# A change to a kernel

A Trainium2 kernel in Tile. Each change is traced through the code before it is run; then its result is given, and at the end why.

## The inputs

From the reference program:

~~~python
D_MODEL = 1024
BATCH = 1
SEQ = 256
DEPTH = 2
CTX_LEN = 256
GRID_W = 64
HEAD_DIM = 64
N_Q_HEADS = 4
N_KV_HEADS = 2
Q_PER_KV = N_Q_HEADS // N_KV_HEADS
Q_W = N_Q_HEADS * HEAD_DIM
KV_W = N_KV_HEADS * HEAD_DIM
FOURIER_GROUPS = 4
FOURIER_GROUP_W = 64
F_W = FOURIER_GROUPS * FOURIER_GROUP_W
N_BRANCH = 4
BRANCH_W = 256
IN_W = 3 * (Q_W + 2 * KV_W) + F_W + N_BRANCH * D_MODEL
Q_BLOCK = 128
WINDOW = 128
NA_KH_MAX = 8
NA_KW = 16
ROPE_THETA = 10000.0
N_EXPERTS = 16
EXPERT_FF = 1024
EC_CAPACITY = 2
N_MOD = 6
DN_ALPHA = (2 * DEPTH) ** 0.25
DN_BETA = (8 * DEPTH) ** -0.25
LN_EPS = 1e-6
RMS_EPS = 1e-6
NEG_INF = -1e30
kernel_name = "hybrid_gated_mixers_ec_moe_dit"
_drawn_inputs = setup_inputs
def setup_inputs(seed: int = 0) -> dict:
    key = jax.random.key(seed)
    ks = jax.random.split(key, 22)
    L, D, E, F = DEPTH, D_MODEL, N_EXPERTS, EXPERT_FF
    def nrm(k, shape, s):
        return jax.random.normal(k, shape, jnp.float32) * s
    return {
        "x": nrm(ks[0], (BATCH, SEQ, D), 1.0),
        "c": nrm(ks[1], (BATCH, D), 1.0),
        "ctx": nrm(ks[2], (BATCH, CTX_LEN, D), 1.0),
        "c_ctx": nrm(ks[3], (D,), 1.0),
        "w_mod": nrm(ks[4], (L, D, N_MOD * D), 0.5 * D ** -0.5),
        "b_mod": nrm(ks[5], (L, N_MOD * D), 0.02),
        "w_in": nrm(ks[6], (L, D, IN_W), D ** -0.5),
        "qk_gain": 1.0 + nrm(ks[7], (L, 2, HEAD_DIM), 0.1),
        "sink_logit": nrm(ks[8], (L, N_Q_HEADS), 0.5),
        "na_rpb": nrm(ks[9], (L, N_Q_HEADS, 2 * NA_KH_MAX - 1, 2 * NA_KW - 1), 0.5),
        "w_branch": nrm(ks[10], (L, N_BRANCH, BRANCH_W, D), DN_BETA * BRANCH_W ** -0.5),
        "w_out": nrm(ks[11], (L, D, D), DN_BETA * D ** -0.5),
        "ln1_g": 1.0 + nrm(ks[12], (L, D), 0.1),
        "ln1_b": nrm(ks[13], (L, D), 0.02),
        "w_router": nrm(ks[14], (L, D, E), D ** -0.5),
        "w_gate": nrm(ks[15], (L, E, D, F), D ** -0.5),
        "w_up": nrm(ks[16], (L, E, D, F), D ** -0.5),
        "w_down": nrm(ks[17], (L, E, F, D), DN_BETA * F ** -0.5),
        "ln2_g": 1.0 + nrm(ks[18], (L, D), 0.1),
        "ln2_b": nrm(ks[19], (L, D), 0.02),
    }
def setup_inputs(seed=0):
    import zlib
    import numpy as np
    out = dict(_drawn_inputs(seed))
    spreads = {}
    factors = {'ctx': 8.0,
     'c_ctx': 4.642,
     'b_mod': 8.0,
     'qk_gain': 8.0,
     'sink_logit': 171.72,
     'na_rpb': 8.0}
    for name, (base, spread) in spreads.items():
        noise = np.random.default_rng([zlib.crc32(name.encode()), seed]).standard_normal(out[name].shape)
        drawn = base * np.exp(spread * noise) if base else spread * noise
        out[name] = __import__('jax').numpy.asarray(drawn.astype(out[name].dtype))
    for name, factor in factors.items():
        out[name] = (out[name] * factor).astype(out[name].dtype)
    return out
~~~

## The kernel

This version passes the check below. Parts that the changes do not touch are left out, as marked.

~~~python
import math
from collections import deque
from contextlib import ExitStack
import concourse.bass as bass
import concourse.tile as tile
from concourse import mybir
from concourse._compat import with_exitstack
F32 = mybir.dt.float32
F32R = mybir.dt.float32r
AF = mybir.ActivationFunctionType
OP = mybir.AluOpType
AX = mybir.AxisListType.X
PSUM = bass.MemoryType.PSUM
D = 1024
S = 256
L = 2
NE = 16
CAP = 32
FF = 1024
NA = 2 * 8 - 1
NB = 2 * 16 - 1
ALPHA = (2 * L) ** 0.25
EPS = 1e-6
GATE0 = 1792
MIX = {"a": (0, 512), "f": (512, 256), "c": (768, 512), "d": (1280, 512)}
BR = {"a": 0, "f": 1, "c": 2, "d": 3}
# ... lines 27 to 33 stand in the diff
def constants():
    import numpy as np
    f4 = np.float32
    p = np.arange(128)
    blocks = {}
    tok = np.arange(S)
    ang = 2 * np.pi * ((tok[:, None] * tok[None, :]) % S) / S
    cs = np.concatenate([np.cos(ang), np.sin(ang)], 1)
    blocks["cs"] = cs.reshape(2, 128, 512).transpose(1, 0, 2).reshape(128, 1024)
    ch = np.arange(64)
# ... lines 44 to 46 left out
    for g in range(2):
        s = slice(g * 64, g * 64 + 64)
        cc[s, s] = np.cos(a64) * norm
        sc[s, s] = -np.sin(a64) * norm
    blocks["cc"], blocks["sc"] = cc, sc
    inv = f4(10000.0) ** (-np.arange(0, 32, 2, dtype=f4) / f4(32))
    cos, sin = np.zeros((S, 64)), np.zeros((S, 64))
    for half, pos in enumerate((tok // 64, tok % 64)):
        a = (pos.astype(f4)[:, None] * inv).astype(np.float64)
        cos[:, half * 32:half * 32 + 32] = np.concatenate([np.cos(a), np.cos(a)], 1)
# ... lines 57 to 64 stand in the diff
    ok = (kc[None, :] >= c0[:128, None]) & (kc[None, :] < c0[:128, None] + 16)
    blocks["nam"] = np.where(ok, 0.0, -1e30)
# ... lines 67 to 72 stand in the diff
    return out, np.eye(128, dtype=f4)
@with_exitstack
def trunk(ctx: ExitStack, tc: tile.TileContext, x, c, ctx_in, c_ctx, w_mod, b_mod, w_in, qk_gain,
          sink_logit, na_rpb, w_branch, w_out, ln1_g, ln1_b, w_router, w_gate, w_up, w_down,
          ln2_g, ln2_b, consts, ident_in, out):
    nc = tc.nc
    V, A, G, T = nc.vector, nc.scalar, nc.gpsimd, nc.tensor
    ctx.enter_context(tc.manual_schedule(engines={mybir.EngineType.SP, mybir.EngineType.Pool}))
# ... lines 81 to 93 stand in the diff
        return pool.tile(shape, dt, name="st", tag="st", bufs=12)
    def ps_mm(shape=(128, 512)):
        return psum.tile(list(shape), F32, name="mm", tag="mm", bufs=4)
    def ps_t(shape=(128, 512)):
        return psum.tile(list(shape), F32, name="pt", tag="pt", bufs=2)
    def ps_s():
        return psum.tile([128, 2, 512], F32, name="ps", tag="ps", bufs=1)
    def bcast_row(ap, n):
        return bass.AP(tensor=ap.tensor, offset=ap.offset, ap=[[0, 128], [1, n]])
    ident = one.tile([128, 128], F32, name="ident")
    A.dma_start(ident, ident_in)
    csrc = one.tile([16, 128], F32, name="csrc")
# ... lines 106 to 111 stand in the diff
    cs_t = const("cs").rearrange("p (t n) -> p t n", t=2)
    cos_t = const("cos").rearrange("p (t n) -> p t n", t=2)
    sin_t = const("sin").rearrange("p (t n) -> p t n", t=2)
    win_t = const("win").rearrange("p (t n) -> p t n", t=2)
    ones = one.tile([128, 128], F32, name="ones")
    V.memset(ones, 1.0)
    neg_half = one.tile([128, 8], F32, name="nhalf")
# ... lines 119 to 128 stand in the diff
    V.memset(affp, 0.0)
# ... lines 130 to 141 stand in the diff
    def silu_c():
        e = t2([16, 128])
        A.activation(e, csrc, AF.Exp, scale=-1.0)
        V.tensor_scalar(e, e, 1.0, None, op0=OP.add)
        V.reciprocal(e, e)
        V.tensor_mul(e, e, csrc)
        p = ps_t([128, 2, 8])
# ... lines 149 to 155 stand in the diff
            def go(t, hf=hf):
                nc.sync.dma_start(t, w_mod[l, hf * 512:hf * 512 + 512, ch * 512:ch * 512 + 512]
# ... lines 158 to 183 stand in the diff
        return modT[l][:, 2 * m + kt // 4, kt % 4, j:j + 1]
    gbc = {}
    def g_bcast(l, m, j):
# ... lines 187 to 197 stand in the diff
        c0, n = MIX[m]
        res = []
        if m == "f":
            def go(t):
                nc.sync.dma_start(t, w_in[l, :, c0:c0 + n].rearrange("(k p) n -> p k n", p=128))
            return [(("in", l, m, 0), [128, 8, 256], go)]
        for hf in range(2):
            def go(t, hf=hf):
# ... lines 206 to 209 left out
    def gate_raw(l, i, dp):
        c0 = GATE0 + i * D + dp * 256
# ... lines 212 to 218 left out
    def wo_raw(l, n, hf):
        def go(t):
            nc.sync.dma_start(t, w_out[l, hf * 512:hf * 512 + 512, n * 512:n * 512 + 512]
                              .rearrange("(k p) n -> p k n", p=128))
        return (("wo", l, n, hf), [128, 4, 512], go)
    def ex_raw(l, e, kind, q):
        w = {"g": w_gate, "u": w_up, "d": w_down}[kind]
        def go(t):
            nc.sync.dma_start(t, w[l, e, q * 256:q * 256 + 256, :].rearrange("(k p) n -> p k n", p=128))
        return (("ex", l, e, kind, q), [128, 2, D], go)
    events = []
# ... lines 230 to 240 stand in the diff
    def layer(l):
        last = l == L - 1
        NT = 2 if last else 4
        NTOK = NT * 128
        hs = st_.get("h")
        loc = {}
        def ut_alloc():
            loc["uh"] = [w8([128, 4, 512], F32R) for _ in range(2)]
            loc["ul"] = [w8([128, 4, 512], F32R) for _ in range(2)]
        def ut(kt):
# ... lines 251 to 257 left out
            A.activation(u[:, 256:512], p[:, 2:4].rearrange("p t n -> p (t n)"), AF.Identity,
                         scale=mod_scalar(l, 1, kt, 1), bias=mod_scalar(l, 0, kt, 1))
            hi, lo = loc["uh"][kt // 4][:, kt % 4], loc["ul"][kt // 4][:, kt % 4]
# ... lines 261 to 266 left out
        def small_loads():
            g6 = one.tile([128, 6, 64], F32, name="g6", tag="g6")
            gq = pool.tile([128, 2, 64], F32, name="gq", tag="gq")
            G.dma_start(gq, bass.AP(tensor=qk_gain.tensor, offset=qk_gain.offset + l * 128, ap=[[0, 128], [1, 128]]))
            V.tensor_copy(g6[:, 0:4], gq[:, 0:1].to_broadcast([128, 4, 64]))
            V.tensor_copy(g6[:, 4:6], gq[:, 1:2].to_broadcast([128, 2, 64]))
            loc["g6"] = g6
            snk = pool.tile([128, 2, 4], F32, name="snk", tag="snk")
# ... lines 275 to 296 stand in the diff
            nts = 4 if (not last or m != "f") else 2
            for t in range(nts):
                a = 256 if last and t >= 2 else 0
                if kp == 0:
                    acc[m, t] = ps_mm([128, n - a])
                p = acc[m, t]
                for kt in (2 * kp, 2 * kp + 1):
                    key = ("in", l, m, 0 if m == "f" else kt // 4)
                    hi, lo = split_done[key]
# ... lines 306 to 310 left out
                if kp == 3:
                    if m == "f":
                        if t == 0:
                            loc["g"] = b4([128, 4, 256])
                        A.activation(loc["g"][:, t], p, AF.Copy)
                    else:
                        xt = t2([128, 512])
                        A.activation(xt[:, a:512], p, AF.Copy)
# ... lines 319 to 325 stand in the diff
            cb = cos_t[:, t].unsqueeze(1).to_broadcast([128, nh, 64])
            s4 = src.rearrange("p h (f b d) -> p h f b d", f=2, b=2)
            b4_ = b.rearrange("p h (f b d) -> p h f b d", f=2, b=2)
            sn = sin_t[:, t].rearrange("p (f b d) -> p f b d", f=2, b=2)
            for blk in range(2):
                V.tensor_tensor(b4_[:, :, :, blk], s4[:, :, :, 1 - blk],
                                sn[:, :, blk].unsqueeze(1).to_broadcast([128, nh, 2, 16]), op=OP.mult)
            V.tensor_tensor(dst, src, cb, op=OP.mult)
            return b
        def post_vec(m, t):
# ... lines 336 to 344 left out
            src = xv
            if m == "a":
# ... lines 347 to 355 left out
                src = xn
# ... lines 357 to 368 left out
        def post_tr(m, t):
# ... lines 370 to 375 left out
            if has_q:
                A.activation(qT[:, :, t * 128:t * 128 + 128], p[:, 0:2], AF.Copy)
            V.tensor_copy(kT[:, :, t * 128:t * 128 + 128], p[:, 2:4])
        br = {}
        def br_alloc(m):
            br[BR[m]] = b4([128, 2, 512])
        def scores(m, u):
# ... lines 383 to 389 stand in the diff
                    q0 = hh * 64
                    T.matmul(s[:, hh], qT[q0:q0 + 64, kv, t * 128:t * 128 + 128], kT[q0:q0 + 64, kv, 0:512],
                             start=True, stop=True)
# ... lines 393 to 403 stand in the diff
                                    op=OP.add)
                sv = s
                snk = loc["snk"][:, :, 2 * kv:2 * kv + 2]
            else:
                _, t = u
                for kv in range(2):
# ... lines 410 to 428 left out
            else:
                dst = nm[:, 0:ng] if ng == 2 else nm[:, 0:4].rearrange("p (h k) -> p h k", h=2)
# ... lines 431 to 435 left out
            if m == "c":
# ... lines 437 to 439 left out
                V.tensor_tensor(ev_, nv_, sk, op=OP.add)
                A.activation(es[:, 0:ng], es[:, 0:ng], AF.Exp)
                V.tensor_tensor(rs[:, 0:ng], rs[:, 0:ng], es[:, 0:ng], op=OP.add)
            V.reciprocal(rs[:, 0:ng], rs[:, 0:ng])
            for n, (hh, a, b, _h) in enumerate(groups):
                V.tensor_scalar(P[:, hh, a:b], P[:, hh, a:b], rs[:, n:n + 1], None, op0=OP.mult)
            loc["P", m, u] = P
# ... lines 447 to 453 stand in the diff
                        kt = 2 * a + k2
                        for hh in range(2):
                            T.transpose(p[:, k2, hh], P[:, hh, kt * 128:kt * 128 + 128], ident)
# ... lines 457 to 463 stand in the diff
                        for hh in range(2):
                            a = kv * 256 + kt * 128
                            T.transpose(p[:, kv, hh], P[:, hh, a:a + 128], ident)
                    dst = pt[:, kt]
                    (A.activation(dst, p, AF.Copy) if kt else V.tensor_copy(dst, p))
            loc["pt", m, u] = pt
        def pv(m, u):
            pt = loc["pt", m, u]
            b = br[BR[m]]
            if u[0] == "lat":
                _, t, kv = u
# ... lines 475 to 480 left out
            else:
                _, t = u
# ... lines 483 to 510 left out
        mg = {}
        def gate_mm(i, dt):
            hi, lo = split_done["gate", l, i, dt // 2]
# ... lines 514 to 520 left out
            loc["gp"] = p
        def prod_mm(i, dt):
            wb = RAW["wb", l, i]
            p = ps_mm([128, NTOK])
            for k in range(2):
                T.matmul(p, wb[:, k, dt * 128:dt * 128 + 128], br[i][:, k, 0:NTOK], start=k == 0, stop=k == 1)
# ... lines 527 to 541 stand in the diff
            hi, lo = w8([128, 4, 512], F32R), w8([128, 4, 512], F32R)
            loc["mh", hf], loc["ml", hf] = hi, lo
# ... lines 544 to 551 stand in the diff
                h = b4([128, D])
                src = (x[0] if t < 2 else ctx_in[0])
                nc.sync.dma_start(h, src[(t % 2) * 128:(t % 2) * 128 + 128, :])
# ... lines 555 to 561 stand in the diff
        def y_mm(n, t):
            p = ps_mm()
            k = 0
            for kt in range(8):
                hi, lo = split_done["wo", l, n, kt // 4]
# ... lines 567 to 590 left out
        NS = NT // 2
        def router():
# ... lines 593 to 606 left out
            nm, e, sm = st([128, 4]), t2([128, 4, NE]), st([128, 4])
# ... lines 608 to 617 left out
        def choose():
# ... lines 619 to 629 left out
            for t in range(2):
                T.transpose(p[:, t], cur[:, t * 128:t * 128 + 128], ident[0:64, 0:64])
            mk = t2([128, 2, 64])
            V.tensor_copy(mk, p)
            p = ps_t([128, 2, 64])
            T.matmul(p[:, 0], const("tri"), mk[:, 0], start=True, stop=True)
            T.matmul(p[:, 1], ones, mk[:, 0], start=True, stop=False)
# ... lines 637 to 643 stand in the diff
                                    mk[:, t, s * 32:s * 32 + NE].unsqueeze(2).to_broadcast([128, NE, 32]),
                                    const("iota").unsqueeze(1).to_broadcast([128, NE, 32]), op=OP.is_equal)
# ... lines 646 to 652 stand in the diff
                    kt = 2 * k2 + q
                    for s in range(NS):
                        for t in range(2):
                            T.matmul(p[:, q, s], st_["h"][2 * s + t][:, kt * 128:kt * 128 + 128],
                                     loc["oh"][t][:, 4 * gr:4 * gr + 4, s * 32:s * 32 + 32],
                                     start=t == 0, stop=t == 1)
# ... lines 659 to 665 stand in the diff
                        else:
                            V.tensor_scalar(dst, p[:, q, s], mod_scalar(l, 4, kt, s), mod_scalar(l, 3, kt, s),
# ... lines 668 to 711 stand in the diff
                T.transpose(p[:, q], a[:, q * 128:q * 128 + 128], ident)
            hT = t2([128, 4, 128])
            A.activation(hT, p, AF.Copy)
            pd = ps_mm()
            for f in range(8):
                w = RAW["ex", l, e, "d", f // 2]
                fh, q = f // 4, f % 4
# ... lines 719 to 791 stand in the diff
            V.tensor_tensor(m, m, g, op=OP.mult)
            V.scalar_tensor_tensor(h, h, ALPHA, m, op0=OP.mult, op1=OP.add)
            bn = st([128, 2, 6])
            for n in range(2):
                V.bn_stats(bn[:, n], h[:, n * 512:n * 512 + 512])
            ln_apply(t, "ln2", bn)
            if last:
# ... lines 799 to 831 left out
        if l == 0:
            def start():
                silu_c()
                load_bias(0)
            ev(start)
# ... lines 837 to 843 stand in the diff
            ev(lambda kt=kt: ut(kt))
        modq = deque()
        if l == 0:
            for ch in range(4, 12):
                modq.append((0, ch))
            for ch in range(12):
                modq.append((1, ch))
        ms = ["a", "f", "c", "d"]
        raws = []
        for m in ms:
            raws += [(m, r) for r in in_raw(l, m)]
        seq = []
        for m in ms:
# ... lines 857 to 864 stand in the diff
            for r in rs:
                hf = r[0][3]
                order[(m, 2 * hf)] = r
        keys = list(order)
        nxt = 0
        for n, (m, kp) in enumerate(seq):
            while nxt < len(keys) and seq.index(keys[nxt]) <= n + 1:
                r = order[keys[nxt]]
                split_ev(r[0], r)
# ... lines 874 to 879 stand in the diff
                    def al():
                        br_alloc("f")
                    f_(al)
                    for s in range(NS):
                        f_(lambda s=s: fourier_a(s))
                        f_(lambda s=s: fourier_b(s), mark=("br", 1) if s == NS - 1 else None)
                else:
                    for t in range(4):
                        ev(lambda m=m, t=t: post_vec(m, t))
                        f_(lambda m=m, t=t: post_tr(m, t))
                    attn_fill(m)
            run_fill(2)
            if modq and n % 2 == 1 and n > 1:
# ... lines 893 to 900 stand in the diff
        pend = [None]
        for n, (i, dp) in enumerate(tiles):
            if dp == 0:
                until(("br", i))
                ev(lambda: None, [wb_raw(l, i)])
            for d2 in range(2):
                dt = dp * 2 + d2
                def unit(i=i, dt=dt):
                    gate_mm(i, dt)
                    pp = prod_mm(i, dt)
# ... lines 911 to 913 left out
                if d2 == 0 and n + 1 < len(tiles):
                    r = gate_raw(l, *tiles[n + 1])
                    split_ev(r[0], r)
                ev(unit)
                run_fill(1 if len(fill) < 20 else 2)
            if modq and n % 1 == 0:
                for _ in range(2 if len(modq) > 16 - n else 1):
                    if not modq:
                        break
# ... lines 923 to 930 stand in the diff
            gate_post(*pend[0])
        if l == 0:
            ev(lambda: None, [(("hre",), None, lambda _: reload_h())])
        ev(last_gate)
        def prep():
            for j in range(NS):
# ... lines 937 to 940 left out
        for hf in range(2):
# ... lines 942 to 944 left out
        for n in range(2):
            for t in range(NT):
                def unit(n=n, t=t):
                    p = y_mm(n, t)
                    prev, yp[0] = yp[0], (n, t, p)
                    if prev:
                        y_post(*prev)
                        if prev[0] == 1:
                            ln_apply(prev[1], "ln1", loc["bn", prev[1]])
# ... lines 954 to 960 stand in the diff
        ev(y_last)
        ev(router)
# ... lines 963 to 992 stand in the diff
    for t in range(4):
        h = b4([128, D])
        src = x[0] if t < 2 else ctx_in[0]
        nc.sync.dma_start(h, src[(t % 2) * 128:(t % 2) * 128 + 128, :])
        h0.append(h)
    st_["h"] = h0
    for l in range(L):
# ... lines 1000 to 1021 stand in the diff
_INS = ['x', 'c', 'ctx', 'c_ctx', 'w_mod', 'b_mod', 'w_in', 'qk_gain', 'sink_logit', 'na_rpb', 'w_branch',
        'w_out', 'ln1_g', 'ln1_b', 'w_router', 'w_gate', 'w_up', 'w_down', 'ln2_g', 'ln2_b']
_OUTS = [((1, 256, 1024), 'float32')]
def kernel(**inputs):
# ... lines 1026 to 1033 left out
    for name, a in [(n, _np.ascontiguousarray(inputs[n])) for n in _INS] + [("consts", tables), ("eye", eye)]:
        arrays[f"in_{name}_dram"] = a
        args.append(nc.dram_tensor(f"in_{name}_dram", a.shape, _mybir.dt.from_np(a.dtype), kind="ExternalInput").ap())
    for i, (shape, dtype) in enumerate(_OUTS):
        dt = _mybir.dt.from_np(_np.dtype(dtype))
        args.append(nc.dram_tensor(f"out_{i}_dram", shape, dt, kind="ExternalOutput").ap())
# ... lines 1040 to 1044 left out
~~~

## The check

Each version is built for the chip and then run in the instruction-level simulator with its race detector on. The run must end, and the outputs must be finite and agree with the reference within bounds. A version can fail by a data race, a semaphore race, a deadlock, NaN or inf, wrong values, a read of memory that it has not written, or a refusal by the build. The simulator fills memory that was never written with NaN and refuses most reads of bytes that still belong to an earlier tile. Tile gives a tile its slot at its first write; tiles of one tag take their slots in the order in which the code first writes them, while other ready work may be reordered; a deadlock over slots is found when the kernel is built.

## Change 1, to the kernel above

~~~diff
--- before.py
+++ after.py
@@ -27,7 +27,7 @@
 CONST_COLS = {}
 _o = 0
 for _n, _w in (("cs", 1024), ("cc", 128), ("sc", 128), ("cos", 128), ("sin", 128),
-               ("win", 512), ("nam", 64), ("tri", 128), ("flip", 128), ("iota", 32)):
+               ("win", 256), ("nam", 64), ("tri", 128), ("flip", 128), ("iota", 32), ("sel", 2)):
     CONST_COLS[_n] = (_o, _o + _w)
     _o += _w
 N_CONST = _o
@@ -57,8 +57,8 @@
         sin[:, half * 32:half * 32 + 32] = np.concatenate([-np.sin(a), np.sin(a)], 1)
     blocks["cos"] = cos.reshape(2, 128, 64).transpose(1, 0, 2).reshape(128, 128)
     blocks["sin"] = sin.reshape(2, 128, 64).transpose(1, 0, 2).reshape(128, 128)
-    win = np.where(np.abs(tok[:, None] - tok[None, :]) <= 128, 0.0, -1e30)
-    blocks["win"] = win.reshape(2, 128, S).transpose(1, 0, 2).reshape(128, 512)
+    lower = np.where(p[None, :] <= p[:, None], 0.0, -1e30)
+    blocks["win"] = np.concatenate([lower, lower.T], 1)
     col = tok % 64
     c0 = np.clip(col - 8, 0, 48)
     kc = np.arange(64)
@@ -67,6 +67,7 @@
     blocks["tri"] = (p[:, None] <= p[None, :]).astype(f4)
     blocks["flip"] = (p[:, None] // 64 * 64 + 63 - p[:, None] % 64 == p[None, :]).astype(f4)
     blocks["iota"] = np.broadcast_to(np.arange(1, 33), (128, 32))
+    blocks["sel"] = (p[:, None] % 32 == np.arange(2)[None, :]).astype(f4)
     out = np.empty((128, N_CONST), f4)
     for n, (a, b) in CONST_COLS.items():
         out[:, a:b] = blocks[n]
@@ -81,13 +82,14 @@
     one = ctx.enter_context(tc.tile_pool(name="one", bufs=1))
     pool = ctx.enter_context(tc.tile_pool(name="pool", bufs=1))
     psum = ctx.enter_context(tc.tile_pool(name="psum", bufs=1, space=PSUM))
-    N_RAW, N_W8, N_B4, N_T2 = 4, 8, 15, 8
+    N_RAW, N_W8, N_T2 = 4, 8, 7
+    N4 = {"b4": 10, "qk": 4, "p": 2, "pt": 2}
     def raw_t(shape):
         return pool.tile(shape, F32, name="raw", tag="raw", bufs=N_RAW)
     def w8(shape, dt=F32):
         return pool.tile(shape, dt, name="w8", tag="w8", bufs=N_W8)
-    def b4(shape, dt=F32):
-        return pool.tile(shape, dt, name="b4", tag="b4", bufs=N_B4)
+    def b4(shape, tag="b4"):
+        return pool.tile(shape, F32, name=tag, tag=tag, bufs=N4[tag])
     def t2(shape, dt=F32):
         return pool.tile(shape, dt, name="t2", tag="t2", bufs=N_T2)
     def st(shape, dt=F32):
@@ -106,6 +108,7 @@
     G.dma_start(csrc[0:8], c.rearrange("o (k p) -> (o k) p", p=128))
     G.dma_start(csrc[8:16], c_ctx.rearrange("(k p) -> k p", p=128))
     cst = one.tile([128, N_CONST], F32, name="cst")
+    A.dma_start(cst, consts)
     def const(n):
         a, b = CONST_COLS[n]
         return cst[:, a:b]
@@ -119,10 +122,8 @@
     V.memset(neg_half, -0.5)
     c_st = one.tile([128, 8, 32], F32, name="c_st")
     V.memset(c_st, 0.0)
-    brow, bT, modT = [], [], []
+    bT, modT = [], []
     for l in range(L):
-        brow.append(one.tile([128, 4, 128], F32, name=f"brow{l}"))
-        V.memset(brow[l], 0.0)
         bT.append(one.tile([128, 48], F32, name=f"bT{l}"))
         modT.append(one.tile([128, 12, 4, 2], F32, name=f"modT{l}"))
     affp = one.tile([128, 2, 2, 32], F32, name="affp")
@@ -130,12 +131,6 @@
     def load_bias(l):
         bsrc = t2([48, 128])
         G.dma_start(bsrc, b_mod[l].rearrange("(k p) -> k p", p=128))
-        for j in range(2):
-            for n, c0 in enumerate((4, 10)):
-                for g in range(4):
-                    G.dma_start(brow[l][g * 32 + j:g * 32 + j + 1, 2 * n:2 * n + 2, :],
-                                bass.AP(tensor=b_mod.tensor, offset=b_mod.offset + l * 6 * D + c0 * 512 + g * 128,
-                                        ap=[[1, 1], [512, 2], [1, 128]]))
         p = ps_t([128, 48])
         T.transpose(p, bsrc, ident[0:48, 0:48])
         V.tensor_copy(bT[l], p)
@@ -149,7 +144,6 @@
         T.transpose(p.rearrange("p j k -> p (j k)"), e, ident[0:16, 0:16])
         V.tensor_copy(c_st[:, :, 0:2].rearrange("p k j -> p j k"), p)
     RAW = {}
-    mrows = {}
     def mod_raw(l, ch):
         out_ = []
         for hf in range(2):
@@ -158,26 +152,23 @@
                                   .rearrange("(k p) n -> p k n", p=128))
             out_.append((("mod", l, ch, hf), [128, 4, 512], go))
         return out_
+    mrows = {}
     def mod_mm(l, ch):
-        p = ps_t([128, 128])
-        for kt in range(8):
-            w = RAW["mod", l, ch, kt // 4]
+        p = ps_t()
+        for r in range(2):
             for g in range(4):
-                T.matmul(p[g * 32:g * 32 + 32, :], c_st[:, kt, :], w[:, kt % 4, g * 128:g * 128 + 128],
-                         start=kt == 0, stop=kt == 7)
-        tag, n = ("grow", 8) if ch in (4, 5, 10, 11) else ("mrow", 2)
-        m = pool.tile([128, 128], F32, name=tag, tag=tag, bufs=n)
+                kt = 4 * r + g
+                T.matmul(p[g * 32:g * 32 + 32, :], c_st[:, kt, :], RAW["mod", l, ch, r][:, g, :],
+                         start=r == 0, stop=r == 1)
+        m = t2([128, 512])
         mrows[l, ch] = m
-        if ch in (4, 5, 10, 11):
-            V.tensor_add(m, p, brow[l][:, (0, 1)[ch % 2] + (2 if ch > 5 else 0), :])
-        else:
-            V.tensor_copy(m, p)
+        V.tensor_copy(m, p)
     def mod_tr(l, ch):
-        p = ps_t([128, 4, 32])
-        T.transpose(p.rearrange("p g j -> p (g j)"), mrows[l, ch], ident)
+        p = ps_t([128, 4, 2])
+        for g in range(4):
+            T.matmul(p[:, g], mrows[l, ch][:, g * 128:g * 128 + 128], const("sel"), start=True, stop=True)
         mt = modT[l][:, ch]
-        V.tensor_tensor(mt, p[:, :, 0:2],
-                        bT[l][:, ch * 4:ch * 4 + 4].unsqueeze(2).to_broadcast([128, 4, 2]), op=OP.add)
+        V.tensor_tensor(mt, p, bT[l][:, ch * 4:ch * 4 + 4].unsqueeze(2).to_broadcast([128, 4, 2]), op=OP.add)
         if ch in (2, 3, 8, 9):
             V.tensor_scalar(mt, mt, 1.0, None, op0=OP.add)
     def mod_scalar(l, m, kt, j):
@@ -187,11 +178,10 @@
         t = b4([128, D])
         gbc[l, m, j] = t
         for n in range(2):
-            row = mrows[l, 2 * m + n]
             p = ps_mm()
             for g in range(4):
-                q = g * 32 + j
-                T.matmul(p[:, g * 128:g * 128 + 128], ident[:, q:q + 1].to_broadcast([128, 128]), row,
+                T.matmul(p[:, g * 128:g * 128 + 128],
+                         modT[l][:, 2 * m + n, g, j:j + 1].to_broadcast([128, 128]), ident,
                          start=True, stop=True)
             A.activation(t[:, n * 512:n * 512 + 512], p, AF.Copy)
     def in_raw(l, m):
@@ -230,11 +220,17 @@
     def ev(fn, raws=(), lead=None):
         events.append((fn, list(raws)))
     split_done = {}
-    def split(key):
+    def after(ins, other):
+        tc.add_manual_dep(ins.ins, other.ins.name,
+                          mybir.DependencyInfo(mybir.DependencyClass.NoSync, mybir.DependencyReason.DATA),
+                          reason="slot order")
+    def split(key, behind=None):
         src = RAW[key]
         shape = [128, src.shape[1], src.shape[2]]
         hi, lo = w8(shape, F32R), w8(shape, F32R)
-        A.activation(hi, src, AF.Copy)
+        i = A.activation(hi, src, AF.Copy)
+        if behind is not None:
+            after(i, behind)
         V.tensor_tensor(lo, src, hi.bitcast(F32), op=OP.subtract)
         split_done[key] = (hi, lo)
     st_ = {}
@@ -275,22 +271,23 @@
             G.dma_start(snk[:, 0], bass.AP(tensor=sink_logit.tensor, offset=sink_logit.offset + l * 4, ap=[[0, 128], [1, 4]]))
             V.tensor_scalar(snk[:, 1], snk[:, 0], 8.0, None, op0=OP.mult)
             loc["snk"] = snk
-            tz = one.tile([128, 4, 6, 64], F32, name="tz", tag="tz")
-            for h2 in range(2):
-                rz = b4([128, 2, 6, 64])
-                for hf in range(2):
-                    for q in range(2):
-                        off = na_rpb.offset + (l * 4 + 2 * h2 + q) * NA * NB + (5 - hf) * NB - 48
-                        G.dma_start(rz[hf * 64:hf * 64 + 64, q],
-                                    bass.AP(tensor=na_rpb.tensor, offset=off, ap=[[1, 64], [NB, 6], [1, 64]]))
-                for q in range(2):
-                    p = ps_t([128, 384])
-                    T.matmul(p, const("flip"), rz[:, q].rearrange("p s k -> p (s k)"), start=True, stop=True)
-                    A.activation(tz[:, 2 * h2 + q].rearrange("p s k -> p (s k)"), p, AF.Copy, scale=8.0)
-            loc["tz"] = tz
             wr = one.tile([128, 8, NE], F32, name="wr", tag="wr")
             G.dma_start(wr, w_router[l].rearrange("(k p) e -> p k e", p=128))
             loc["wr"] = wr
+        def bias_table():
+            loc["tz"] = []
+            for h2 in range(2):
+                tz = b4([128, 2, 6, 64])
+                loc["tz"].append(tz)
+                for q in range(2):
+                    rz = t2([128, 6, 64])
+                    for hf in range(2):
+                        off = na_rpb.offset + (l * 4 + 2 * h2 + q) * NA * NB + (5 - hf) * NB - 48
+                        G.dma_start(rz[hf * 64:hf * 64 + 64],
+                                    bass.AP(tensor=na_rpb.tensor, offset=off, ap=[[1, 64], [NB, 6], [1, 64]]))
+                    p = ps_t([128, 384])
+                    T.matmul(p, const("flip"), rz.rearrange("p s k -> p (s k)"), start=True, stop=True)
+                    A.activation(tz[:, q].rearrange("p s k -> p (s k)"), p, AF.Copy, scale=8.0)
         acc = {}
         def proj_unit(m, kp):
             c0, n = MIX[m]
@@ -319,7 +316,7 @@
                         loc["x", m, t] = xt
         qk, vv = {}, {}
         def post_alloc(m):
-            qk[m] = (b4([128, 2, 512]), b4([128, 2, 512]))
+            qk[m] = (b4([128, 2, 512], "qk"), b4([128, 2, 512], "qk"))
             vv[m] = pool.tile([128, 4, 128], F32, name="v", tag="v", bufs=2)
         def rope(dst, src, t, nh):
             b = t2([128, 6, 64])[:, 0:nh]
@@ -383,7 +380,7 @@
             qT, kT = qk[m]
             s = ps_s()
             nm, rs = st([128, 8]), st([128, 8])
-            P = b4([128, 2, 512])
+            P = b4([128, 2, 512], "p")
             if u[0] == "lat":
                 _, t, kv = u
                 for hh in range(2):
@@ -393,11 +390,12 @@
                 groups = [(hh, 0, 512, 2 * kv + hh) for hh in range(2)]
                 ng = 2
                 if m == "c":
-                    V.tensor_tensor(s[:, :, 0:256], s[:, :, 0:256],
-                                    win_t[:, t].unsqueeze(1).to_broadcast([128, 2, 256]), op=OP.add)
+                    a = 128 * (1 - t)
+                    V.tensor_tensor(s[:, :, a:a + 128], s[:, :, a:a + 128],
+                                    win_t[:, t].unsqueeze(1).to_broadcast([128, 2, 128]), op=OP.add)
                 if m == "d":
                     a = (2 - 2 * t) * 64
-                    tzv = loc["tz"].rearrange("p h s k -> p h (s k)")[:, 2 * kv:2 * kv + 2, a:a + 256]
+                    tzv = loc["tz"][kv].rearrange("p h s k -> p h (s k)")[:, :, a:a + 256]
                     V.tensor_tensor(s[:, :, 0:256], s[:, :, 0:256], tzv, op=OP.add)
                     s4 = s[:, :, 0:256].rearrange("p h (r k) -> p h r k", k=64)
                     V.tensor_tensor(s4, s4, const("nam").unsqueeze(1).unsqueeze(1).to_broadcast([128, 2, 4, 64]),
@@ -447,7 +445,7 @@
         def p_tr(m, u):
             P = loc["P", m, u]
             if u[0] == "lat":
-                pt = b4([128, 4, 2, 128])
+                pt = b4([128, 4, 2, 128], "pt")
                 for a in range(2):
                     p = ps_t([128, 2, 2, 128])
                     for k2 in range(2):
@@ -457,7 +455,7 @@
                     dst = pt[:, 2 * a:2 * a + 2]
                     (A.activation(dst, p, AF.Copy) if a else V.tensor_copy(dst, p))
             else:
-                pt = b4([128, 2, 2, 2, 128])
+                pt = b4([128, 2, 2, 2, 128], "pt")
                 for kt in range(2):
                     p = ps_t([128, 2, 2, 128])
                     for kv in range(2):
@@ -527,15 +525,13 @@
             return p
         def gate_post(i, dt, gp, pp):
             e = t2([128, NTOK])
-            A.activation(e, gp, AF.Exp, scale=-1.0)
-            V.tensor_scalar(e, e, 1.0, None, op0=OP.add)
-            V.reciprocal(e, e)
+            A.activation(e, gp, AF.Tanh, scale=0.5)
             if i == 0:
                 if dt % 2 == 0:
                     mg[dt // 2] = b4([128, 2, 512])
-                V.tensor_tensor(mg[dt // 2][:, dt % 2, 0:NTOK], e, pp, op=OP.mult)
+                V.scalar_tensor_tensor(mg[dt // 2][:, dt % 2, 0:NTOK], e, 1.0, pp, op0=OP.add, op1=OP.mult)
             else:
-                V.tensor_tensor(e, e, pp, op=OP.mult)
+                V.scalar_tensor_tensor(e, e, 1.0, pp, op0=OP.add, op1=OP.mult)
                 m = mg[dt // 2][:, dt % 2, 0:NTOK]
                 G.tensor_tensor(m, m, e, op=OP.add)
         def merged_split(hf):
@@ -544,8 +540,10 @@
             for q in range(2):
                 src = mg[2 * hf + q][:, :, 0:NTOK]
                 h_, l_ = hi[:, 2 * q:2 * q + 2, 0:NTOK], lo[:, 2 * q:2 * q + 2, 0:NTOK]
-                A.activation(h_, src, AF.Copy)
-                V.tensor_tensor(l_, src, h_.bitcast(F32), op=OP.subtract)
+                A.activation(h_, src, AF.Copy, scale=0.5)
+                for k in range(2):
+                    loc["ms"] = V.scalar_tensor_tensor(l_[:, k], src[:, k], 0.5, h_[:, k].bitcast(F32),
+                                           op0=OP.mult, op1=OP.subtract)
         def reload_h():
             hs_ = []
             for t in range(4):
@@ -555,7 +553,8 @@
                 hs_.append(h)
             st_["h"] = hs_
         def ln_load(key, g_, b_):
-            t = (b4([128, D]), b4([128, D]))
+            tag = "b4" if key == "ln1" else "p"
+            t = (b4([128, D], tag), b4([128, D], tag))
             G.dma_start(t[0], bcast_row(g_[l], D))
             G.dma_start(t[1], bcast_row(b_[l], D))
             loc[key] = t
@@ -637,7 +636,7 @@
             T.matmul(p[:, 1], const("tri"), mk[:, 1], start=False, stop=True)
             V.tensor_tensor(mk, p, mk, op=OP.mult)
             W = 32 * NS
-            oh = [b4([128, NE, W]) for _ in range(2)]
+            oh = [b4([128, NE, W], "qk") for _ in range(2)]
             for t in range(2):
                 for s in range(NS):
                     V.tensor_tensor(oh[t][:, :, s * 32:s * 32 + 32],
@@ -646,7 +645,7 @@
             loc["oh"] = oh
         W = 32 * NS
         def gather(gr):
-            xs = w8([128, 8, 4, W])
+            xs = [b4([128, 4, 4, W], g) for g in ("p", "pt")]
             for k2 in range(4):
                 p = ps_mm([128, 2, NS, 4, 32])
                 for q in range(2):
@@ -659,7 +658,7 @@
                 for q in range(2):
                     kt = 2 * k2 + q
                     for s in range(NS):
-                        dst = xs[:, kt, :, s * 32:s * 32 + 32]
+                        dst = xs[kt // 4][:, kt % 4, :, s * 32:s * 32 + 32]
                         if (q + s) % 2:
                             A.activation(dst, p[:, q, s], AF.Identity, scale=mod_scalar(l, 4, kt, s),
                                          bias=mod_scalar(l, 3, kt, s))
@@ -668,44 +667,37 @@
                                             op0=OP.mult, op1=OP.add)
             loc["xs", gr] = xs
         def scat_mat(gr):
-            dup = 128 // W
-            ow = []
-            for t in range(2):
-                o = t2([128, 4, dup, W])
-                ow.append(o.rearrange("p e u c -> p e (u c)"))
-                for s in range(NS):
-                    oh = loc["oh"][t][:, 4 * gr:4 * gr + 4, s * 32:s * 32 + 32]
-                    af = affp[:, t, s, 4 * gr:4 * gr + 4]
-                    for u in range(dup):
-                        G.tensor_tensor(o[:, :, u, s * 32:s * 32 + 32], oh,
-                                        af.unsqueeze(2).to_broadcast([128, 4, 32]), op=OP.mult)
-            sm = [b4([128, 2, 2, 128]) for _ in range(2)]
-            for h in range(2):
-                p = ps_t([128, 2, 2, 128])
-                for q in range(2):
-                    for t in range(2):
-                        T.transpose(p[:, q, t], ow[t][:, 2 * h + q], ident)
-                A.activation(sm[h], p, AF.Copy)
+            ow = t2([128, NS, 2, 4, 32])
+            for s in range(NS):
+                for t in range(2):
+                    G.tensor_tensor(ow[:, s, t], loc["oh"][t][:, 4 * gr:4 * gr + 4, s * 32:s * 32 + 32],
+                                    affp[:, t, s, 4 * gr:4 * gr + 4].unsqueeze(2).to_broadcast([128, 4, 32]),
+                                    op=OP.mult)
+            p = ps_t([128, NS, 2, 128])
+            for s in range(NS):
+                for t in range(2):
+                    T.transpose(p[:, s, t], ow[:, s, t].rearrange("p e c -> p (e c)"), ident)
+            sm = pool.tile([128, NS, 2, 128], F32, name="sm", tag="sm", bufs=2)
+            A.activation(sm, p, AF.Copy)
             loc["sm", gr] = sm
+            loc["y", gr] = [b4([128, D], "qk") for _ in range(NS)]
         moe = {}
+        def swiglu(n, pg, pu):
+            a = t2([n, 512])
+            A.activation(a, pg, AF.Tanh, scale=0.5)
+            V.scalar_tensor_tensor(a, a, 1.0, pg, op0=OP.add, op1=OP.mult)
+            V.scalar_tensor_tensor(a, a, 0.5, pu, op0=OP.mult, op1=OP.mult)
+            return a
         def gu0(e):
             xs = loc["xs", e // 4]
             pg, pu = ps_mm(), ps_mm()
-            for q in range(4):
+            for kt in range(8):
                 for kind, p in (("g", pg), ("u", pu)):
-                    w = RAW["ex", l, e, kind, q]
-                    for k in range(2):
-                        kt = 2 * q + k
-                        for fh in range(2):
-                            T.matmul(p[fh * 64:fh * 64 + 64], xs[:, kt, e % 4], w[:, k, fh * 512:fh * 512 + 512],
-                                     start=kt == 0, stop=kt == 7)
-            a = t2([128, 512])
-            A.activation(a, pg, AF.Exp, scale=-1.0)
-            V.tensor_scalar(a, a, 1.0, None, op0=OP.add)
-            V.reciprocal(a, a)
-            V.tensor_tensor(a, a, pg, op=OP.mult)
-            V.tensor_tensor(a, a, pu, op=OP.mult)
-            return a
+                    w = RAW["ex", l, e, kind, kt // 2]
+                    for fh in range(2):
+                        T.matmul(p[fh * 64:fh * 64 + 64], xs[kt // 4][:, kt % 4, e % 4],
+                                 w[:, kt % 2, fh * 512:fh * 512 + 512], start=kt == 0, stop=kt == 7)
+            return swiglu(128, pg, pu)
         def down0(e, a):
             p = ps_t([128, 4, 128])
             for q in range(4):
@@ -719,73 +711,55 @@
                 for dh in range(2):
                     T.matmul(pd[dh * 64:dh * 64 + 64], hT[:, q, fh * 64:fh * 64 + 64],
                              w[:, f % 2, dh * 512:dh * 512 + 512], start=f == 0, stop=f == 7)
-            y = t2([128, 512])
-            A.activation(y, pd, AF.Copy)
-            return y
-        def scat0(e, y):
-            sm = loc["sm", e // 4][(e % 4) // 2]
-            for s in range(2):
-                for t in range(2):
-                    p = ps_s()
-                    for dh in range(2):
-                        r = dh * 64 + s * 32
-                        T.matmul(p[:, dh], sm[r:r + 32, e % 2, t], y[r:r + 32], start=True, stop=True)
-                    pv_ = p.rearrange("p a b -> p (a b)")
-                    if e == 0:
-                        moe[2 * s + t] = b4([128, D])
-                        V.tensor_copy(moe[2 * s + t], pv_)
-                    else:
-                        V.tensor_tensor(moe[2 * s + t], moe[2 * s + t], pv_, op=OP.add)
+            r = (e % 4) * 32
+            for dh in range(2):
+                for s in range(2):
+                    src = pd[dh * 64 + s * 32:dh * 64 + s * 32 + 32]
+                    dst = loc["y", e // 4][s][r:r + 32, dh * 512:dh * 512 + 512]
+                    (V.tensor_copy(dst, src) if s else A.activation(dst, src, AF.Copy))
         def gu1(e):
             xs = loc["xs", e // 4]
             p = ps_mm()
-            for q in range(4):
+            for kt in range(8):
                 for j, kind in enumerate(("g", "u")):
-                    w = RAW["ex", l, e, kind, q]
-                    for k in range(2):
-                        kt = 2 * q + k
-                        for fh in range(2):
-                            r = j * 64 + fh * 32
-                            T.matmul(p[r:r + 32], xs[:, kt, e % 4], w[:, k, fh * 512:fh * 512 + 512],
-                                     start=kt == 0, stop=kt == 7)
-            a = t2([64, 512])
-            A.activation(a, p[0:64], AF.Exp, scale=-1.0)
-            V.tensor_scalar(a, a, 1.0, None, op0=OP.add)
-            V.reciprocal(a, a)
-            V.tensor_tensor(a, a, p[0:64], op=OP.mult)
-            V.tensor_tensor(a, a, p[64:128], op=OP.mult)
-            return a
+                    w = RAW["ex", l, e, kind, kt // 2]
+                    for fh in range(2):
+                        r = j * 64 + fh * 32
+                        T.matmul(p[r:r + 32], xs[kt // 4][:, kt % 4, e % 4],
+                                 w[:, kt % 2, fh * 512:fh * 512 + 512], start=kt == 0, stop=kt == 7)
+            return swiglu(64, p[0:64], p[64:128])
         def down1(e, a):
             p = ps_t([128, 4, 64])
             for q in range(4):
                 T.transpose(p[:, q], a[:, q * 128:q * 128 + 128], ident[0:64, 0:64])
             hT = t2([128, 4, 64])
             A.activation(hT, p, AF.Copy)
-            pd = ps_mm()
-            for q in range(4):
-                for fh in range(2):
-                    f = fh * 4 + q
-                    w = RAW["ex", l, e, "d", f // 2]
+            pd = ps_mm([128, 256])
+            for f in range(8):
+                w = RAW["ex", l, e, "d", f // 2]
+                fh, q = f // 4, f % 4
+                for dq in range(4):
+                    T.matmul(pd[dq * 32:dq * 32 + 32], hT[:, q, fh * 32:fh * 32 + 32],
+                             w[:, f % 2, dq * 256:dq * 256 + 256], start=f == 0, stop=f == 7)
+            r = (e % 4) * 32
+            for dq in range(4):
+                dst = loc["y", e // 4][0][r:r + 32, dq * 256:dq * 256 + 256]
+                src = pd[dq * 32:dq * 32 + 32]
+                (V.tensor_copy(dst, src) if dq % 2 else A.activation(dst, src, AF.Copy))
+        def scat(gr):
+            for s in range(NS):
+                for t in range(2):
+                    p = ps_s()
                     for dh in range(2):
-                        r = dh * 64 + fh * 32
-                        T.matmul(pd[r:r + 32], hT[:, q, fh * 32:fh * 32 + 32],
-                                 w[:, f % 2, dh * 512:dh * 512 + 512], start=q == 0, stop=q == 3)
-            y = t2([128, 512])
-            A.activation(y, pd, AF.Copy)
-            return y
-        def scat1(e, y):
-            sm = loc["sm", e // 4][(e % 4) // 2]
-            for t in range(2):
-                p = ps_s()
-                for dh in range(2):
-                    r = dh * 64
-                    T.matmul(p[:, dh], sm[r:r + 64, e % 2, t], y[r:r + 64], start=True, stop=True)
-                pv_ = p.rearrange("p a b -> p (a b)")
-                if e == 0:
-                    moe[t] = b4([128, D])
-                    V.tensor_copy(moe[t], pv_)
-                else:
-                    V.tensor_tensor(moe[t], moe[t], pv_, op=OP.add)
+                        T.matmul(p[:, dh], loc["sm", gr][:, s, t], loc["y", gr][s][:, dh * 512:dh * 512 + 512],
+                                 start=True, stop=True)
+                    pv_ = p.rearrange("p a b -> p (a b)")
+                    k = 2 * s + t
+                    if gr == 0:
+                        moe[k] = b4([128, D])
+                        V.tensor_copy(moe[k], pv_)
+                    else:
+                        V.tensor_tensor(moe[k], moe[k], pv_, op=OP.add)
         def moe_end(t):
             h, m = st_["h"][t], moe[t]
             g = gbc[l, 5, t // 2]
@@ -837,7 +811,6 @@
             for ch in range(4):
                 ev(lambda ch=ch: mod_mm(0, ch), mod_raw(0, ch))
                 ev(lambda ch=ch: mod_tr(0, ch))
-            ev(lambda: None, [(("cst",), None, lambda _: nc.sync.dma_start(cst, consts))])
         ev(small_loads)
         ev(ut_alloc)
         for kt in range(8):
@@ -857,8 +830,8 @@
             for kp in range(4):
                 seq.append((m, kp))
         loaded = set()
-        def split_ev(key, r):
-            ev(lambda: split(key), [r])
+        def split_ev(key, r, behind=None):
+            ev(lambda: split(key, behind and loc[behind]), [r])
         order = {}
         for m in ms:
             rs = in_raw(l, m)
@@ -874,6 +847,8 @@
                 nxt += 1
             if kp == 0 and m != "f":
                 ev(lambda m=m: post_alloc(m))
+            if kp == 2 and m == "d":
+                ev(bias_table)
             ev(lambda m=m, kp=kp: proj_unit(m, kp))
             if kp == 3:
                 if m == "f":
@@ -893,8 +868,7 @@
                 ll, ch = modq.popleft()
                 ev(lambda ll=ll, ch=ch: (load_bias(1) if (ll, ch) == (1, 0) else None))
                 ev(lambda ll=ll, ch=ch: mod_mm(ll, ch), mod_raw(ll, ch))
-                if ch not in (4, 5, 10, 11):
-                    ev(lambda ll=ll, ch=ch: mod_tr(ll, ch))
+                ev(lambda ll=ll, ch=ch: mod_tr(ll, ch))
         tiles = [(i, dp) for i in range(4) for dp in range(4)]
         r0 = gate_raw(l, 0, 0)
         split_ev(r0[0], r0)
@@ -923,8 +897,7 @@
                     ll, ch = modq.popleft()
                     ev(lambda ll=ll, ch=ch: (load_bias(1) if (ll, ch) == (1, 0) else None))
                     ev(lambda ll=ll, ch=ch: mod_mm(ll, ch), mod_raw(ll, ch))
-                    if ch not in (4, 5, 10, 11):
-                        ev(lambda ll=ll, ch=ch: mod_tr(ll, ch))
+                    ev(lambda ll=ll, ch=ch: mod_tr(ll, ch))
         while fill:
             run_fill(1)
         def last_gate():
@@ -954,7 +927,7 @@
                 ev(unit)
                 if n == 0 and t == NT - 1:
                     for hf in range(2):
-                        split_ev(("wo", l, 1, hf), wo_raw(l, 1, hf))
+                        split_ev(("wo", l, 1, hf), wo_raw(l, 1, hf), "ms")
         def y_last():
             y_post(*yp[0])
             ln_apply(yp[0][1], "ln1", loc["bn", yp[0][1]])
@@ -963,30 +936,28 @@
         ev(choose)
         ev(lambda: gather(0))
         ev(lambda: scat_mat(0))
-        gu, down, scat = (gu1, down1, scat1) if last else (gu0, down0, scat0)
-        prevy = [None]
+        gu, down = (gu1, down1) if last else (gu0, down0)
         for e in range(NE):
             gus = [ex_raw(l, e, k, q) for q in range(4) for k in ("g", "u")]
-            ds = [ex_raw(l, e, "d", q) for q in ((0, 2, 1, 3) if last else (0, 1, 2, 3))]
+            ds = [ex_raw(l, e, "d", q) for q in range(4)]
             box = {}
             def s1(e=e, box=box):
                 box["a"] = gu(e)
             ev(s1, gus)
-            if prevy[0] is not None:
-                ev(lambda pb=prevy[0], e=e: scat(e - 1, pb["y"]))
+            if e % 4 == 0 and e:
+                ev(lambda e=e: scat(e // 4 - 1))
             if e % 4 == 2 and e < 14:
                 ev(lambda e=e: gather(e // 4 + 1))
                 ev(lambda e=e: scat_mat(e // 4 + 1))
             def s2(e=e, box=box):
-                box["y"] = down(e, box["a"])
+                down(e, box["a"])
             ev(s2, ds)
-            prevy[0] = box
         def moe_prep():
             for j in range(NS):
                 g_bcast(l, 5, j)
             ln_load("ln2", ln2_g, ln2_b)
         ev(moe_prep)
-        ev(lambda pb=prevy[0]: scat(NE - 1, pb["y"]))
+        ev(lambda: scat(3))
         for t in range(NT):
             ev(lambda t=t: moe_end(t))
     h0 = []
@@ -1000,22 +971,21 @@
         layer(l)
     LEAD = 16
     flat = [(j, r) for j, (fn, rs) in enumerate(events) for r in rs]
-    pos = 0
-    exn = [0]
+    pos, used, n_ex = 0, 0, 0
     for j, (fn, rs) in enumerate(events):
-        need = 0
-        while pos < len(flat) and (flat[pos][0] <= j or (pos < len(flat) and
-              sum(1 for q in flat[max(0, pos - LEAD):pos] if q[0] > j) < LEAD)):
+        used += len(rs)
+        while pos < min(len(flat), used + LEAD):
             key, shape, go = flat[pos][1]
             if shape is None:
-                if flat[pos][0] > j + 6:
-                    break
                 go(None)
             else:
-                is_ex = key[0] == "ex"
-                if is_ex and flat[pos][0] > j and not any(e[0] == "x" for e in ()):
-                    pass
-                RAW[key] = raw_t(shape)
+                if key[0] == "ex":
+                    ring = n_ex % (N_RAW + N_W8)
+                    n_ex += 1
+                    RAW[key] = raw_t(shape) if ring < N_RAW else w8(shape)
+                else:
+                    n_ex = 0
+                    RAW[key] = raw_t(shape)
                 go(RAW[key])
             pos += 1
         fn()
~~~

### Trace

1. Hunks in order.
- Constants: `win` shrinks from 512 to 256 columns (two triangles); new `sel` [128,2]; the `cst` load moves to `A.dma_start`.
- Tags: `t2` 8→7; `b4` 15→10; new `qk` 4, `p` 2, `pt` 2.
- `brow` removed. `mod_mm` writes `ps_t()` [128,512] with 4 column tiles; `mrows` go to `t2`; `mod_tr` multiplies by `sel`; `g_bcast` reads `modT`; `mod_tr` now runs for every ch.
- `after()` and `split(behind)`: a NoSync edge for `("wo", l, 1, hf)`.
- `bias_table`: `tz` in `b4`, `rz` in `t2`, traced at m="d", kp=2.
- q/k tiles → `qk`, `P` → `p`, `pt` → `pt`; the window mask covers one 128 block.
- `gate_post` uses Tanh; `merged_split` applies 0.5.
- ln2 rows → `p`; `oh` → `qk`; `xs` → `p` and `pt`; `sm` has its own tag, bufs 2; `y` → `qk`; `scat` per group of 4 experts; `swiglu`.
- Prefetch: lead of 16 raws; expert weights ring over `raw` (4) and `w8` (8).

2. Modulation. `p[g*32:g*32+32]` accumulates kt=g and kt=4+g: four groups in four quadrants of one bank. The Trainium skill, PSUM — Partial Sum Buffer, says groups in different quadrants of a bank are independent. `sel[p,j] = (p%32==j)` sums rows g*32+j over g, giving the full contraction; `c_st` columns 2..31 are zero. Each `mod_tr` matmul is start and stop on disjoint columns; clearing bits leaves data. The bias comes from `bT` for all ch, so `brow` is replaced. `g_bcast`: lhsT[k,m]=modT[k], rhs=ident gives out[m,n]=modT[n]. m=2 gives ch 4,5; m=5 gives ch 10,11; neither receives the +1. Closed.

3. Window. t=0: a=128, keys 128+j with query i need j≤i, which is `lower`. t=1: a=0, query 128+i with key j needs j≥i, which is `lower.T`. The same-block distance is at most 127. Correct.

4. `merged_split`. mg holds (tanh(g/2)+1)·pp = 2·sigmoid·pp. `h_` = 0.5·src rounded; `l_` = (src·0.5) − h_. Correct. `swiglu`: (tanh+1)·pg, then ·0.5·pu, equals silu·pu; each op has one PSUM input.

5. `tz` in `b4` with 10 slots, layer 0. The `b4` tiles include h0 ×4, `g` (fourier), the fourier `AS` tiles, br tiles, tz ×2, mg ×4, gbc, ln1 rows, reload ×4. During attention: h0 is freed after `ut`; br×4 + g + tz×2 = 7, not counting the fourier `AS` tiles. During gates: br 4 + mg 4 = 8, with tz possibly live; `until(("br", i))` for i=0 lets mg start while d attention still runs: 4+2+4 = 10, provided `g` is freed. Is the reload a threat? `("hre",)` has shape None, and the old guard `if flat[pos][0] > j + 6: break` is gone, so `reload_h` is traced 16 raws ahead, about 13 gate tiles early. Write order of `b4` is code order, so four h tiles are first written early in the gate loop, ahead of some mg tiles.

6. Count of step 5. Gate-loop raws in layer 0: 16 gate, 4 wb, and the remaining mod chunks at 2 raws each. modq starts with 20; the seq loop pops at n=3,5,…,15, seven pops, leaving 13 chunks = 26 raws. Step 5's "13 tiles early" is too large early on, but needs a count from the end. At n=0 len 13 ≤ 16 gives one pop each, n=0..12. Raws per tile n: wb (dp=0), gate n+1 (n<15), mod ×2 (n≤12). Backwards from hre: n=15:0, 14:1, 13:1, 12:4 (6), 11:3 (9), 10:3 (12), 9:3 (15), 8: two mod. So hre is traced around the end of tile 8 or start of 9, where i=2. All four mg were written during i=0. br0 and br1 are dead; live are mg 4, br2, br3, tz 2 at worst = 8, plus 4 h = 12. The h loads block on SP until tz frees (d attention, no SP loads) or br2 frees. br2 needs gate raws 10, 11, which were issued before hre. `run_fill` lines are left out, but tz frees without SP, giving 6+4 = 10. Resolvable.

7. After the gates: h 4, mg 4, gbc NS=2, ln1 2 = 12 in `b4`. br is dead, so gbc fits at 10; ln1 rows wait for mg release by `merged_split`. Their DMAs sit on Pool, which is manually scheduled; the Pool adds into mg come in `last_gate`, traced before `prep`. This frees.

8. MoE `qk`, layer 0 (NS=2): `oh` 2 tiles live until scat_mat(3); `y[0]` 2 tiles make 4. `y[1]` is first written in down(4), after `scat(0)` traced at e=4. Fits. y rows: each expert writes 32 rows × both halves, so all 128 rows are written before `scat`. Partition-shifted 32-row copies start at multiples of 32; source and destination quadrants differ, with a single input.

9. `xs` in `p` and `pt`, 2 slots each: size 4·4·64·4 = 4096 B. xs(g+1) is written at e%4==2 while xs(g) is live: 2. ln2 rows need both `p` slots, after gu(15); `moe_prep` follows. Layer 1's `P` waits on `moe_end` of layer 0, which does not depend on it.

10. Expert ring with lead 16. The ring has 12 slots in trace, lead 16 exceeds it, but slots are given at first write, so SP simply blocks. The first expert loads are traced 16 raws before `s1(0)`. Before them come wo raws: (0,0),(0,1),(1,0),(1,1). So twelve or more ex raws are traced before the wo splits and `merged_split`, among them ring 4..11, eight `w8` tiles. At the first `split_ev(("wo",l,0,0))`, used includes it; pos reaches 16 further: 3 wo + 13 ex raws. So ex raws 4..11 are traced, as first writes of tag `w8`, before the hi/lo of the wo splits and before `mh`/`ml`. Earlier still: hre and the last gate raws precede by little, so at gate tile 14 the lead already reaches hre, 4 wo and about 11 ex raws.

11. Tiles of one tag are first written in code order. The eight ex tiles take all 8 `w8` slots before the wo hi/lo and `mh`/`ml` get one. Those ex tiles are released only by gu0(0)/down0(0), which need `xs`, hence `h` after ln1, hence `y_mm`, which needs `mh`, `ml` and wo hi/lo: 4 + 4 `w8` tiles. Also uh/ul (4 slots) stay live until the last `gate_mm`, and a later gate split needs slots behind the ex tiles. The wait is a cycle. The `after` edge orders only ACT behind `ms` and frees no slot.

12. Weighing. The arithmetic and layouts close. The `w8` cycle of steps 10–11 follows from printed lines on every schedule, given tag order equal to code order; it should be found at build. The `b4` pressure of step 6 is secondary. Forecast: deadlock.

Verdict before the run: it deadlocks (chance of passing: 22 in 100).

### Result

The version deadlocked.

~~~text
DeadlockException: Deadlock detected!
Tile raw_2757 (needed by I-2758, InstDMACopy from kernel.py::211) is waiting for a slot of tag 'raw' (without tag= or offset=, a tile's tag is its name) of pool 'pool' (bufs=4); all of that tag's slots are held by raw_2557, raw_2637, raw_2660, raw_2730.
If the tiles on a line above must be live at the same time, raise bufs= for their tag or give some of them another tag.
  line 1010, in kernel: with _tile.TileContext(nc) as tc:
~~~

## Trying a fix

Step 11 found it, in its clause on a later gate split. `raw_2757` is the first `w_out` load. `raw_2557`, `raw_2637`, `raw_2660` and `raw_2730` are the last `w_branch` tile and gates 13, 14 and 15. A repair must trace `w8` prefetches after the layer's last `split`.

~~~diff
--- before.py
+++ after.py
@@ -982,4 +982,6 @@
                 if key[0] == "ex":
                     ring = n_ex % (N_RAW + N_W8)
+                    if ring >= N_RAW and ("wo", key[1], 1, 1) not in split_done:
+                        break
                     n_ex += 1
                     RAW[key] = raw_t(shape) if ring < N_RAW else w8(shape)
~~~

The ring's `w8` tiles now come behind every gate and `wo` split and behind `mh`/`ml`, so no split waits for a load queued behind it on SP. The first expert event comes after the last split, so its loads are still traced in time. Risks are faults not yet reached: `b4` in layer 1, where two `h` tiles stay live beside `br`, `tz` and `mg`, and the expert code, including its copies across quadrants. Chance of passing: 66 in 100.

The patched version passed the check.

The run confirms that holding the `w8` expert loads back removes the deadlock, in the check only, as the patched version was not run on a chip. The patch cures the fault and gives up only the early expert loads from a layer's fifth on. The cause's "must" is too strong: expert loads kept in `raw`, as before change 1, would also stay clear of the splits. Matching the raw names to gates rests partly on left-out lines.

## Why change 1 failed

The deciding rule, from the check's description, is that tiles of one tag are first written in code order. SP also keeps its traced order under `manual_schedule`. In layer 0 the fifth expert load, the first in `w8`, is traced at the `mod_mm` event of gate tile 11, ahead of the split for gate tile 13. On SP it stands behind four `wo` loads and four expert loads in `raw`. The first `wo` load waits for a `raw` slot, and gate tile 13's raw is freed only by that split, whose `w8` tiles come after the expert one. The kernel before change 1 used `raw_t` for every prefetched weight load.

On a chip. The build stops while the instructions are being ordered, so no program exists and nothing reaches a chip.

The trace in hindsight. Steps 10–11 decided it: expert `w8` tiles are traced ahead of splits they depend on. The counts of 13 and 11 expert raws hold.

Step 11, "The eight ex tiles take all 8 `w8` slots", is false. None is written, because SP stalls earlier at the `wo` load. The cycle closes at gate tile 13's split, with 3 expert `w8` tiles ahead of it, a case step 11 added only as an aside.

Step 5, "about 13 gate tiles early", is false. The reload is traced at the end of tile 8, as step 6 corrected. Step 5's "ahead of some mg tiles" is false for the same reason: all four mg tiles are first written before tile 8.

Step 6 rested on left-out `run_fill` lines. The patched version keeps that `b4` pressure and the early reload, so neither is a fault in the check.

To carry over. When prefetched loads start sharing a pool tag with compute tiles, count the lead in trace positions and find the compute tiles written after a prefetched one. Then check whether that prefetch, or a load queued ahead of it, needs slots that only this compute frees.
